# A change to a kernel

A Trainium2 kernel in raw Bass. Each change is traced through the code before it is run; then its result is given, and at the end why.

## The inputs

From the reference program:

~~~python
D_MODEL = 1024
BATCH = 1
SEQ = 1024
DEPTH = 2
N_META = 16
BLOCK_Q = 128
PAD = BLOCK_Q - N_META
HG_WIDTH = D_MODEL // 2
HG_HEADS = 4
HG_DK = HG_WIDTH // HG_HEADS
HG_DV = HG_WIDTH // HG_HEADS
HG_CHUNK = 64
DA_WIDTH = D_MODEL // 4
DA_HEADS = 4
DA_DV = DA_WIDTH // DA_HEADS
DA_DQK = DA_DV // 2
FX_WIDTH = D_MODEL // 4
FX_HEADS = 4
FX_DH = FX_WIDTH // FX_HEADS
MIX_WIDTH = HG_WIDTH + DA_WIDTH + FX_WIDTH
IN_SIZES = (HG_WIDTH, HG_WIDTH, HG_WIDTH, HG_WIDTH,
            DA_WIDTH, DA_WIDTH, DA_WIDTH,
            FX_WIDTH, FX_WIDTH, FX_WIDTH, FX_HEADS)
IN_WIDTH = sum(IN_SIZES)
N_GROUPS = 4
EXPERTS_PER_GROUP = 8
N_EXPERTS = N_GROUPS * EXPERTS_PER_GROUP
TOP_K = 2
D_EXPERT = D_MODEL // 2
MOE_BLOCK = 128
ROPE_THETA = 10000.0
EPS = 1e-6
NEG = -1e30
TINY = 1e-30
kernel_name = "hymba_hgrn2_diff_fox_hmoe"
_drawn_inputs = setup_inputs
def setup_inputs(seed: int = 0) -> dict:
    key = jax.random.key(seed)
    ks = jax.random.split(key, 20)
    nrm = jax.random.normal
    f32 = jnp.float32
    return {
        "x": nrm(ks[0], (BATCH, SEQ, D_MODEL), f32),
        "meta_tokens": nrm(ks[1], (N_META, D_MODEL), f32),
        "norm_mix": 1.0 + 0.02 * nrm(ks[2], (DEPTH, D_MODEL), f32),
        "w_in": nrm(ks[3], (DEPTH, D_MODEL, IN_WIDTH), f32) * D_MODEL ** -0.5,
        "hgrn_lb": 0.5 * nrm(ks[4], (DEPTH, HG_WIDTH), f32),
        "hgrn_norm": 1.0 + 0.02 * nrm(ks[5], (DEPTH, HG_DV), f32),
        "diff_lambda": 0.1 * nrm(ks[6], (DEPTH, 4, DA_DQK), f32),
        "diff_norm": 1.0 + 0.02 * nrm(ks[7], (DEPTH, DA_DV), f32),
        "fox_bias": 3.0 + 0.1 * nrm(ks[8], (DEPTH, FX_HEADS), f32),
        "fox_norm": 1.0 + 0.02 * nrm(ks[9], (DEPTH, FX_DH), f32),
        "w_out": nrm(ks[10], (DEPTH, MIX_WIDTH, D_MODEL), f32) * MIX_WIDTH ** -0.5,
        "norm_ffn": 1.0 + 0.02 * nrm(ks[11], (DEPTH, D_MODEL), f32),
        "w_group": nrm(ks[12], (DEPTH, D_MODEL, N_GROUPS), f32) * D_MODEL ** -0.5,
        "b_group": 0.01 * nrm(ks[13], (DEPTH, N_GROUPS), f32),
        "w_router": nrm(ks[14], (DEPTH, D_MODEL, N_EXPERTS), f32) * D_MODEL ** -0.5,
        "b_router": 0.01 * nrm(ks[15], (DEPTH, N_EXPERTS), f32),
        "w1": nrm(ks[16], (DEPTH, N_EXPERTS, D_MODEL, D_EXPERT), f32) * D_MODEL ** -0.5,
        "w3": nrm(ks[17], (DEPTH, N_EXPERTS, D_MODEL, D_EXPERT), f32) * D_MODEL ** -0.5,
        "w2": nrm(ks[18], (DEPTH, N_EXPERTS, D_EXPERT, D_MODEL), f32) * D_EXPERT ** -0.5,
        "norm_final": 1.0 + 0.02 * nrm(ks[19], (D_MODEL,), f32),
    }
def setup_inputs(seed=0):
    import zlib
    import numpy as np
    out = dict(_drawn_inputs(seed))
    spreads = {}
    factors = {'b_group': 3.755, 'b_router': 3.046, 'norm_final': 2.835}
    for name, (base, spread) in spreads.items():
        noise = np.random.default_rng([zlib.crc32(name.encode()), seed]).standard_normal(out[name].shape)
        drawn = base * np.exp(spread * noise) if base else spread * noise
        out[name] = __import__('jax').numpy.asarray(drawn.astype(out[name].dtype))
    for name, factor in factors.items():
        out[name] = (out[name] * factor).astype(out[name].dtype)
    return out
~~~

## The kernel

This version passes the check below. Parts that the changes do not touch are left out, as marked.

~~~python
import math
from contextlib import ExitStack
import numpy as np
import concourse.bass as bass
from concourse import mybir
F32 = mybir.dt.float32
I32 = mybir.dt.int32
F32R = mybir.dt.float32r
ALU = mybir.AluOpType
ACT = mybir.ActivationFunctionType
AX = mybir.AxisListType
D = 1024
SEQ = 1024
DEPTH = 2
META = 16
L = META + SEQ
P = 128
T = 1 + SEQ // P
KD = D // P
HEADS = 4
HW = 128
AW = 64
DQK = AW // 2
BAND_DA = HEADS * 4 * HW
BAND_FX = BAND_DA + HEADS * 2 * AW
BAND_V = BAND_FX + HEADS * 2 * AW
BAND_FF = BAND_V + 2 * HEADS * AW
GROUPS = 4
PER_GROUP = 8
EXPERTS = GROUPS * PER_GROUP
ROUTES = GROUPS + EXPERTS
F = D // 2
KF = F // P
EPS = 1e-6
TINY = 1e-30
NEG = -1e30
SMALL = P // 2
SPAN = P + SMALL
ROUNDS = EXPERTS
SLOTS = (ROUNDS + 2) * SPAN
assert SLOTS % P == 0 and 2 * L // (SMALL + 1) <= ROUNDS
assert (EXPERTS + (2 * L - EXPERTS) // P + 1) // 2 <= ROUNDS
LEVELS = [64, 32, 16, 8, 4, 2, 1]
NL = len(LEVELS) + 1
PHASES = 8
ONE = 1
def rows(j):
    return META if j == 0 else P
def cols(j):
    return slice(0, META) if j == 0 else slice(META + P * (j - 1), META + P * j)
def chunks(n):
    return [(a, min(a + 512, n)) for a in range(0, n, 512)]
BANK = 512
def side_of(u, j):
    return 0 if u % 2 == 0 else 3 * BANK - (META if j == T - 1 else 0)
def pieces(at, n):
    cuts = [at] + [x for x in range(512, 4096, 512) if at < x < at + n] + [at + n]
    return [(a - at, b - at) for a, b in zip(cuts, cuts[1:])]
def bundles(j):
    return [list(range(i, min(i + 4, j + 1))) for i in range(0, j + 1, 4)]
FIRST = [sum(len(bundles(i)) for i in range(j)) for j in range(T + 1)]
BUNDLES = FIRST[T]
ALL = 2 * HEADS
TILES = ALL * T
TURNS = ALL * BUNDLES
def maps_of(n):
    return 2 if n < HEADS else 1
UNITS = [(n, j, c) for n in range(ALL) for j in range(T) for c in range(maps_of(n))]
LAST = [max(u for u, (n, j, _) in enumerate(UNITS) if n * T + j == t) for t in range(TILES)]
def ahead(t):
    upto = [min(LAST[i] + 2, len(UNITS) - 1) for i in (t - 1, t) if i >= 0]
    return list(range((upto[0] if t else 1) + 1, upto[-1] + 1))
def first_turn(t):
    return t // T * BUNDLES + FIRST[t % T]
CUTS = [(0, 260), (260, 520), (520, 780), (780, L)]
PARTS = len(CUTS)
QA = [0]
QD = [0]
for n_ in range(ALL):
    QA.append(QA[-1] + (3 * PARTS if n_ < HEADS else 2 * PARTS + 1))
    QD.append(QD[-1] + PARTS)
SLOTS_OF = 6
PLAN_DA = {
    0: [["b1@6"], ["d0@2"], ["a2.0@1"], ["e0@6"], ["f0@2"], ["a2.1@1"]],
    1: [["c1@6"], [], ["a2.2@1"], ["d1@6"], [], ["e1@6", "a2.3@1"]],
    2: [["g@4"], ["f1@6"], ["b2@2"], [], [], ["c2@6"]],
    3: [["a3.0@2"], ["d2@6"], [], ["e2@6", "a3.1@2"], [], ["f2@6", "a3.2@2"]],
    4: [[], ["a3.3@2"], [], [], ["b3@6"], []],
    5: [["o@6"], ["a0.0@2+"], ["c3@6"], [], ["d3@6", "a0.1@2+"], []],
    6: [["e3@6"], ["a0.2@2+"], ["f3@6"], [], ["h@6", "a0.3@2+"], []],
    7: [[], ["b0@6+"], [], ["a1.0@6+"], [], ["a1.1@6+"]],
    8: [[], ["a1.2@6+"], [], ["a1.3@6+"], ["c0@2+"], []]}
PLAN_FX = {
    7: [[], ["a0.0@6+"], [], ["a0.1@6+"], [], ["a0.2@6+"]],
    8: [[], ["a0.3@6+"], ["a1.0@2+"], [], ["a1.1@2+"], []],
    0: [[], ["a1.2@2"], [], ["a1.3@2"], [], []],
    1: [["a2.0@6"], [], ["a2.1@6"], [], ["a2.2@6"], []],
    2: [["g@2"], [], ["a2.3@6"], [], [], ["a3.0@2"]],
    3: [[], [], ["a3.1@2"], [], [], []],
    4: [[], ["a3.2@2"], [], [], [], []],
    5: [["a3.3@2"], [], [], [], [], []],
    6: [[], [], ["o@6"], [], ["h@6"], []]}
DURING_V = [[(0, p) for p in now] for now in (
    ["a0@2"], ["b0@7"], ["a1@2"], ["c0@7"], ["d0@2", "b1@7"], ["e0@2"], ["f0@7", "a2@2"], ["c1@7"], ["d1@2", "b2@7"],
    ["e1@2"], ["f1@7", "a3@2"], ["c2@7"], ["d2@2", "b3@7"], ["e2@2"], ["f2@7", "c3@2"], ["d3@7"], ["e3@2"], ["f3@7"])]
DURING_V[15].append((1, "a0@6"))
DURING_V[17].append((1, "b0@5"))
DURING_V += [[(1, "a1@6")]]
def pieces_at(slot):
    n, at = divmod(slot, T * SLOTS_OF)
    j, s = divmod(at, SLOTS_OF)
# ... lines 112 to 114 left out
    for plan in (PLAN_DA, PLAN_FX):
        for piece in plan.get(j, [[]] * SLOTS_OF)[s]:
            target = n + 2 if piece[-1] == "+" else n + 1
            piece = piece.rstrip("+")
            if piece[0] in "ohg":
                mine = (n >= 1 or piece[0] != "g") and (plan is PLAN_DA) == (n + 1 < HEADS)
            else:
                mine = target < ALL and (plan is PLAN_DA) == (target < HEADS)
            if mine:
                out.append((n - 1 if piece[0] == "g" else n if piece[0] in "oh" else target, piece))
    return out
class Steps:
    def __init__(self, engine, semaphore, every, base=0):
        self.engine, self.semaphore, self.every, self.base = engine, semaphore, every, ONE + base
    def begin(self, turn):
        self.turn, self.n = turn, 0
        self.last = (self.semaphore, self.base + turn * self.every)
    def made(self, instruction):
        self.n += 1
        instruction.then_inc(self.semaphore, 1)
        self.last = (self.semaphore, self.base + self.turn * self.every + self.n)
    def after(self, semaphore, value):
        self.last = (semaphore, ONE + value)
    def settle(self):
        self.engine.wait_ge(*self.last)
    def end(self):
        assert self.n == self.every, (self.semaphore, self.n, self.every)
def build(nc, A, out, stop=PHASES, depth=DEPTH):
    nc.disable_value_cache = True
    with ExitStack() as ctx:
        def sb(name, shape, dt=F32):
            return ctx.enter_context(nc.sbuf_tensor(name, shape, dt))
        from_one = []
        def signal(name):
            return ctx.enter_context(nc.semaphore(name))
        def sem(name):
            from_one.append(signal(name))
            return from_one[-1]
        h = sb("h", [P, T, D])
        ident = sb("ident", [P, P])
        causal = sb("causal", [P, P])
        with nc.sbuf_tensor("gamma", [P, D], F32) as gamma:
# ... lines 157 to 185 left out
        ARENA = 41456
        with nc.sbuf_tensor("arena", [P, ARENA], F32) as arena:
            pass
        SCRATCH = KD * L + T * D
        ROUNDED = 9 * L + 2 * P + 3 * L
        below = sb("below", [P, SCRATCH])
        rounded = sb("rounded", [P, ROUNDED], F32R)
# ... lines 193 to 196 left out
            def __init__(self, at):
                self.at = at
            def take(self, *shape, parts=P):
                n = int(np.prod(shape))
                assert self.at + n <= ARENA - P, (self.at + n, ARENA)
                v = arena[0:parts, self.at:self.at + n]
                self.at += n
                if len(shape) == 2:
                    v = v.rearrange("p (a b) -> p a b", a=shape[0])
                if len(shape) == 3:
                    v = v.rearrange("p (a b c) -> p a b c", a=shape[0], b=shape[1])
                return v
        HGRN_LOADS = 2 * KD * 2 * HW + NL * P + L
# ... lines 210 to 216 left out
        QK = s.take(len(LEVELS), L)
# ... lines 218 to 224 left out
        AT = s.take(2, P)
        KtT = s.take(2, P)
        S = s.take(2, P)
# ... lines 228 to 234 left out
        def operands_of(n):
            return sets[(n + 1) % 2]
# ... lines 237 to 242 left out
        DK = rounded[:, at:at + L]
# ... lines 244 to 253 left out
        V = s.take(T, 2 * HEADS * AW)
        WT = s.take(3, 512)
# ... lines 256 to 258 left out
        SK, SQ = cos, sin
        swap = s.take(P)
        w_ff = s.take(KD, HEADS)
        fx_c = s.take(1 + 1 + HEADS)
        OT = s.take(4 * P + META)
        twice = s.take(AW)
        ah = s.take(T, AW)
        rinv_a = s.take(2, 2 * T)
        w_qk = [mix[:, 0:KD, D - 2 * P + b * P:D - P + b * P] for b in range(2)]
        def weights_in(n, j, c):
            t = n * T + j
            if n < HEADS:
                return powers[3] if c else powers[t % 3]
            return powers[(0, 3, 1, 2)[(t - HEADS * T) % 4]]
        def turned_out(j):
            if j == 0:
                return OT[0:AW, 4 * P:4 * P + META]
            return OT[:, (j - 1) % 4 * P:(j - 1) % 4 * P + P]
        def fold_of(kind):
            return {"o": range(0, 1), "h": range(1, 5), "g": range(5, T)}[kind]
# ... lines 279 to 305 left out
        E = [s.take(T, EXPERTS), s.take(T, EXPERTS)]
# ... lines 307 to 332 left out
        after = s.take(ROUNDS)
# ... lines 334 to 343 left out
        XT = s.take(KD, P)
        XS = s.take(KD, SMALL)
        sg = s.take(F)
        G = s.take(F)
        GT = s.take(KF, P)
        yb = s.take(2, D)
        assert s.at <= SCRATCH
        s = Place(SCRATCH)
        W2.append(s.take(KF, D))
        W1.append(s.take(KD, F))
        W3.append(s.take(KD, F))
        W2.append(s.take(KF, D))
        s = Place(SCRATCH + HGRN_LOADS)
        ya = s.take(2 * (T - 1), D).rearrange("p (j k) d -> p j k d", k=2)
        assert s.at + D <= ARENA - P
        ps = ctx.enter_context(nc.psum_tensor("ps", [P, 8, 512], F32))
        flat = ps[:, :, :].rearrange("p b n -> p (b n)")
        bigps = [flat[:, 0:1536], flat[:, 1536:3072]]
        xg = nc.dram_tensor("xg", (SLOTS, D), F32, kind="Internal").ap()
        decay_rows = nc.dram_tensor("decay_rows", (2, HEADS, L), F32, kind="Internal").ap()
        met, passed = signal("met"), signal("passed")
        s_start, s_par, s_x0 = signal("s_start"), signal("s_par"), signal("s_x0")
        s_init, s_initd = signal("s_init"), signal("s_initd")
        s_zero, s_zfill = signal("s_zero"), signal("s_zfill")
        s_gamma, s_clean = signal("s_gamma"), signal("s_clean")
        v_own = sem("v_own")
        n_rstd, n_u, n_tp, n_ua, n_uv, n_act = [], [], [], [], [], []
        for which in ("mixn", "ffnn", "last"):
            n_rstd.append(sem(which + "_rstd"))
            n_u.append(sem(which + "_u"))
            n_act.append(sem(which + "_act"))
            if which != "last":
                n_tp.append(sem(which + "_tp"))
                n_ua.append(sem(which + "_ua"))
                n_uv.append(sem(which + "_uv"))
        h_const, h_wfq, h_wig = signal("h_const"), signal("h_wfq"), signal("h_wig")
        h_f, h_q, h_ig, h_igc = sem("h_f"), sem("h_q"), sem("h_ig"), sem("h_igc")
        h_gexp, h_clamped, h_logf, h_diff = sem("h_gexp"), sem("h_clamped"), sem("h_logf"), sem("h_diff")
        h_decay, h_factor, h_glast = sem("h_decay"), sem("h_factor"), sem("h_glast")
        h_lvl, h_at, h_ktT, h_ktTc = sem("h_lvl"), sem("h_at"), sem("h_ktT"), sem("h_ktTc")
        h_o, h_oc, h_ds, h_S = sem("h_o"), sem("h_oc"), sem("h_ds"), sem("h_S")
        h_eg, h_ss, h_rstd, h_out = sem("h_eg"), sem("h_ss"), sem("h_rstd"), sem("h_out")
        h_v, h_a = sem("h_v"), sem("h_a")
        t_w = [signal("t_w0"), signal("t_w1")]
        t_proj, t_raw, t_perm, t_rot = sem("t_proj"), sem("t_raw"), sem("t_perm"), sem("t_rot")
        t_parts, t_rep, t_qa, t_qd = sem("t_parts"), sem("t_rep"), sem("t_qa"), sem("t_qd")
        t_dk, t_dec = sem("t_dk"), signal("t_dec")
        t_S, t_max, t_P, t_W = sem("t_S"), sem("t_max"), sem("t_P"), sem("t_W")
        t_T, t_WT, t_pv, t_oc = sem("t_T"), sem("t_WT"), sem("t_pv"), sem("t_oc")
        t_ss, t_rstd, t_out = sem("t_ss"), sem("t_rstd"), sem("t_out")
        t_row, t_ah = sem("t_row"), sem("t_ah")
        t_v, t_a = sem("t_v"), sem("t_a")
        v_w, v_t, v_p, v_c = signal("v_w"), signal("v_t"), sem("v_p"), sem("v_c")
        f_w, f_st = signal("f_w"), signal("f_st")
        f_p, f_x, f_act, f_d = (sem(n) for n in ("f_p", "f_x", "f_act", "f_d"))
        p_w = signal("p_w")
        p_tp, p_ta, p_tv, p_mm, p_h = (sem(n) for n in ("p_tp", "p_ta", "p_tv", "p_mm", "p_h"))
        r_w, r_sc, r_done = signal("r_w"), signal("r_sc"), sem("r_done")
        r_turn = sem("r_turn")
        r_lg, r_v, r_exp, r_m, r_rank, r_cnt, r_dest, r_A, r_tot = (sem(n) for n in (
            "r_lg", "r_v", "r_exp", "r_m", "r_rank", "r_cnt", "r_dest", "r_A", "r_tot"))
        m_x = [signal("m_x0"), signal("m_x1")]
        m_w13 = [signal("m_w13_0"), signal("m_w13_1")]
        m_w2 = [signal("m_w2_0"), signal("m_w2_1")]
        m_xt, m_xtc, m_h, m_e, m_v, m_g, m_gt, m_gtc, m_ya, m_yv = (sem(n) for n in (
            "m_xt", "m_xtc", "m_h", "m_e", "m_v", "m_g", "m_gt", "m_gtc", "m_ya", "m_yv"))
        m_up, m_y = [sem("m_up0"), sem("m_up1")], [sem("m_y0"), sem("m_y1")]
        m_out = [signal("m_out0"), signal("m_out1")]
        c_y = [signal(f"c_y{n}") for n in range(T // 2 + 1)]
        c_h = sem("c_h")
        s_store = signal("s_store")
        block = ctx.enter_context(nc.Block())
        ENG = 5
        def wait_alone(engine, semaphore, value):
            engine.wait_ge(semaphore, value)
            engine.sem_inc(passed, 1)
        def all_met(layer, phase):
            return layer * ((PHASES - 1) * ENG - 1) + (phase + 1) * ENG - 1
        def meet(engine, layer, phase):
            engine.sem_inc(passed, 1)
            engine.drain().then_inc(met, 1)
            wait_alone(engine, met, all_met(layer, phase))
        CLEANS = 9
        @block.sync
        def _(sp):
            def load_gamma(row):
                sp.dma_start(gamma[:, :], row.partition_broadcast(P)).then_inc(s_gamma, 16)
            sp.dma_start(ident[:, :], A["c_ident"]).then_inc(s_start, 16)
            sp.dma_start(h[0:META, 0, :], A["meta_tokens"]).then_inc(s_x0, 16)
# ... lines 433 to 445 left out
            with sp.Fori(0, depth) as layer:
                load_gamma(A["norm_mix"][layer])
                if stop > 1:
                    w = A["w_in"][layer].rearrange("(p k) c -> p k c", k=KD)
                    sp.dma_start(w_fq, w[:, :, 0:2 * HW]).then_inc(h_wfq, 16)
                    sp.dma_start(w_ig, w[:, :, 2 * HW:4 * HW]).then_inc(h_wig, 16)
                    sp.dma_start(masks, A["c_masks"]).then_inc(h_const, 16)
                    sp.dma_start(reset, A["c_reset"].partition_broadcast(P)).then_inc(h_const, 16)
                meet(sp, layer, 0)
                if stop > 1:
                    def load_qk(n):
                        b = n % 2 if n < HEADS + 2 else 1
                        at = BAND_DA + n * 2 * AW
                        w = A["w_in"][layer].rearrange("(p k) c -> p k c", k=KD)
                        sp.dma_start(w_qk[b], w[:, :, at:at + 2 * AW]).then_inc(t_w[b], 16)
                    load_qk(0)
                    load_qk(1)
                    with sp.Fori(1, HEADS) as head:
                        t = layer * HEADS + head
                        w = A["w_in"][layer].rearrange("(p k) c -> p k c", k=KD)
                        wait_alone(sp, h_q, ONE + t)
# ... lines 467 to 475 left out
                if stop > 2:
# ... lines 477 to 480 left out
                    for n in (2, 3, 4, 5):
                        wait_alone(sp, t_proj, ONE + layer * ALL * PARTS + (n - 1) * PARTS)
                        load_qk(n)
                    wait_alone(sp, f_st, layer * 32 + 32)
                    wait_alone(sp, t_dk, ONE + layer * 3 + 2)
                    for head in range(HEADS):
                        rows_of = decay_rows[0:2, head:head + 1].rearrange("a h n -> a (h n)")
                        sp.dma_start(SK[32 * head + 2:32 * head + 4], rows_of).then_inc(t_dec, 16)
                        sp.dma_start(SQ[32 * head:32 * head + 2], rows_of).then_inc(t_dec, 16)
                    wait_alone(sp, t_dk, ONE + layer * 3 + 3)
                    for n in (6, 7):
                        wait_alone(sp, t_proj, ONE + layer * ALL * PARTS + n * PARTS)
                        load_qk(n)
                    load_gamma(A["norm_ffn"][layer])
                    wait_alone(sp, t_proj, ONE + layer * ALL * PARTS + ALL * PARTS)
                    sp.dma_start(w_o, A["w_out"][layer].rearrange("(k p) c -> p k c", p=P)).then_inc(p_w, 16)
                    meet(sp, layer, 2)
                    meet(sp, layer, 3)
                if stop > 5:
                    sp.dma_start(w_r, A["w_route"][layer].rearrange("(p k) c -> p k c", k=KD)).then_inc(r_w, 16)
                    sp.dma_start(b_r, A["b_route"][layer].partition_broadcast(P)).then_inc(r_w, 16)
                    for dst, src in ((earlier, "c_earlier"), (valid, "c_valid"), (first4, "c_first4"), (first8, "c_first8"),
                                     (blk_no, "c_blk_no")):
                        sp.dma_start(dst, A[src]).then_inc(r_w, 16)
# ... lines 505 to 536 left out
        def _(act):
            nc.scalar.preload_act_table_set("natural_log_exp_and_others")
            steps = [Steps(act, n_act[0], 2 * T), Steps(act, n_act[1], 2 * T), Steps(act, n_act[2], 2 * (T - 1))]
            def norm_stats(which, turn, j, count=T, first=0):
                r, st = rows(j), steps[which]
                st.made(act.activation(junk[which][0:r], h[0:r, j, :], ACT.Square, accum_out=ss[0:r, j:j + 1]))
                st.settle()
                st.made(act.activation(lnss[0:r, j:j + 1], ss[0:r, j:j + 1], ACT.Ln, bias=eps[0:r, :],
                                       scale=1.0 / D))
                st.settle()
                act.activation(rstd[0:r, j:j + 1], lnss[0:r, j:j + 1], ACT.Exp, scale=-0.5)\
                   .then_inc(n_rstd[which], 1)
            def norm_copy(which, turn, j):
                r = rows(j)
                act.wait_ge(n_tp[which], ONE + turn * 2 * T + 2 * j + 1)
                act.activation((uT, uT2)[which][:, 0:4, cols(j)], ps[:, 2, :].rearrange("p (k n) -> p k n", k=4)[:, :, 0:r],
                               ACT.Copy).then_inc(n_ua[which], 1)
# ... lines 554 to 558 left out
            def piece_act(layer, n, piece):
# ... lines 560 to 562 left out
                x = int(piece[1])
                (lo, hi), H0 = CUTS[x], layer * ALL * PARTS
                ops, done = operands_of(n), layer * QA[ALL] + QA[n]
                if kind == "a" and n < HEADS:
                    act.wait_ge(t_proj, ONE + H0 + n * PARTS + x + 1)
                    act.wait_ge(t_parts, ONE + layer * HEADS * PARTS + n * PARTS + x)
                    act.activation(raw[:, 0:hi - lo], ps[:, bank, 0:hi - lo], ACT.Copy).then_inc(t_raw, 1)
                elif kind == "a":
                    act.wait_ge(t_proj, ONE + H0 + n * PARTS + x + 1)
                    act.activation(ops[1][AW:2 * AW, lo:hi], ps[AW:2 * AW, bank, 0:hi - lo], ACT.Copy).then_inc(t_qa, 1)
                    act.wait_ge(t_qa, ONE + done + 2 * x + 1)
                    act.activation(ops[1][0:AW, lo:hi], ops[1].bitcast(F32)[AW:2 * AW, lo:hi], ACT.Copy)\
                       .then_inc(t_qa, 1)
                else:
                    g = "cde".index(kind)
                    act.wait_ge(t_rep, ONE + layer * HEADS * 4 * PARTS + n * 4 * PARTS + 4 * x + g + 1)
                    act.activation(ops[g][:, lo:hi], ps[:, bank, 0:hi - lo], ACT.Copy).then_inc(t_qa, 1)
            def during_act(layer, at):
                for n, piece in DURING_V[at - 1] if at else []:
                    piece_act(layer, n, piece)
            def pieces_act(layer, slot):
                for n, piece in pieces_at(slot - 1):
                    piece_act(layer, n, piece)
            def decay_act(layer, n):
                act.wait_ge(t_dec, layer * 2 * HEADS * 16 + 2 * HEADS * 16)
                act.activation(operands_of(n)[3], SQ, ACT.Copy, scale=fx_c[:, 2 + n - HEADS:3 + n - HEADS])\
                   .then_inc(t_qa, 1)
            def attend_act(layer):
                U0, G0, J0 = layer * len(UNITS), layer * TURNS, layer * TILES
                def exps(u):
                    n, j, c = UNITS[u]
                    t, r, wide_, side, at = n * T + j, rows(j), META + P * j, side_of(u, j), 2 * j + c
                    act.wait_ge(t_max, ONE + U0 + u + 1)
                    if c == 0 and t >= 3:
                        act.wait_ge(t_T, ONE + G0 + first_turn(t - 2 if t <= HEADS * T else t - 3))
                    act.activation(weights_in(n, j, c)[0:r, 0:wide_], flat[0:r, side:side + wide_], ACT.Exp,
                                   bias=negmax[0:r, at:at + 1], accum_out=rowsum[0:r, at:at + 1]).then_inc(t_P, 1)
                def turned(t, b):
                    n, j = divmod(t, T)
                    g, tiles, r = first_turn(t) + b, bundles(j)[b], rows(j)
                    act.wait_ge(t_T, ONE + G0 + g + 1)
                    if g >= 3:
                        act.wait_ge(t_pv, ONE + G0 + g - 2)
                    wide_ = r if j == 0 else P * len(tiles)
                    act.activation(WT[0:r, g % 3, 0:wide_], ps[0:r, 5, 0:wide_], ACT.Copy).then_inc(t_WT, 1)
                def copy_out(t):
                    n, j = divmod(t, T)
                    at = t % 2 * P
                    act.wait_ge(t_pv, ONE + G0 + first_turn(t + 1))
                    done = (layer * ALL + n) * 3
                    if j == 0 and n:
                        act.wait_ge(t_row, ONE + done - 2)
                    if j == 1:
                        act.wait_ge(t_row, ONE + done)
                    if j == 5:
                        act.wait_ge(t_row, ONE + done + 2)
                    act.activation(turned_out(j), ps[0:P if j else AW, 7, at:at + rows(j)], ACT.Copy).then_inc(t_oc, 1)
                exps(0)
                exps(1)
                for t in range(TILES + 2):
                    n, j = divmod(t, T)
                    slot = t * SLOTS_OF
                    if j == 4 and 1 <= n < ALL:
                        head_rstd(t_ss, t_a, t_rstd, layer * ALL + n - 1, AW)
                    new = ahead(t) if t < TILES else []
                    late = new[1:] if n < HEADS and j == T - 2 else []
                    mine = 1 <= t <= TILES and (t - 1) // T < HEADS
                    parts_ = len(bundles((t - 1) % T)) if mine else 0
                    if new:
# ... lines 632 to 642 left out
                    pieces_act(layer, slot + 3)
                    if parts_ > 1:
                        turned(t - 1, 1)
                    pieces_act(layer, slot + 4)
                    if parts_ > 2:
                        turned(t - 1, 2)
                    for u in late:
                        exps(u)
                    pieces_act(layer, slot + 5)
                    if HEADS - 1 <= n < ALL - 1 and j == (6 if n < HEADS else 5):
                        decay_act(layer, n + 1)
                head_rstd(t_ss, t_a, t_rstd, layer * ALL + ALL - 1, AW)
            def head_rstd(ready, own, done, turn, width):
                act.wait_ge(ready, ONE + turn + 1)
                act.activation(lnss[:, :], ss[:, :], ACT.Ln, bias=eps[:, :], scale=1.0 / width).then_inc(own, 1)
                act.wait_ge(own, ONE + turn + 1)
                act.activation(rstd[:, :], lnss[:, :], ACT.Exp, scale=-0.5).then_inc(done, 1)
            with act.Fori(0, depth) as layer:
                act.wait_ge(s_x0, 16 * T)
# ... lines 662 to 675 left out
                        def copy_ig(j):
                            r = rows(j)
                            act.wait_ge(h_ig, ONE + t * T + j + 1)
                            if j == 0:
                                act.wait_ge(h_o, ONE + t * T)
                                act.wait_ge(h_ds, ONE + t * (T - 1))
                                act.wait_ge(h_out, ONE + t)
                            act.activation(ig[0:r, j, :], ps[0:r, 6 + j % 2, 0:2 * HW], ACT.Copy).then_inc(h_igc, 1)
# ... lines 684 to 721 left out
                    def copy_v(j):
                        act.wait_ge(v_p, ONE + layer * T + j + 1)
                        act.activation(V[0:rows(j), j, :], ps[0:rows(j), 3 + j % 2, :], ACT.Copy).then_inc(v_c, 1)
# ... lines 725 to 744 left out
                    def copy_mT(j):
                        act.wait_ge(p_tp, ONE + layer * 2 * T + 2 * j + 1)
                        act.wait_ge(p_mm, ONE + layer * T + max(j - 1, 0))
                        act.activation(mT[:, j % 2, 0:4, 0:rows(j)],
                                       ps[:, 6, :].rearrange("p (k n) -> p k n", k=4)[:, :, 0:rows(j)],
                                       ACT.Copy).then_inc(p_ta, 1)
# ... lines 751 to 833 left out
        def _(pe):
            def norm_turn(which, turn, j):
                pe.wait_ge(n_u[which], ONE + turn * T + j + 1)
                pe.wait_ge(n_ua[which], ONE + turn * T + j)
                pe.wait_ge(n_uv[which], ONE + turn * T + j)
                for k in range(KD):
                    bank = 2 if k < 4 else 5
                    mm = pe.transpose(ps[:, bank, (k % 4) * P:(k % 4 + 1) * P], mix[:, j, k * P:(k + 1) * P],
                                      ident[:, :])
                    if k % 4 == 3:
                        mm.then_inc(n_tp[which], 1)
            pe.wait_ge(s_start, 16)
            def project(dst, w, lo, hi):
                for a, b in chunks(L):
                    for k in range(KD):
                        mm = pe.matmul(dst[0:hi - lo, a:b], w[:, k, lo:hi], uT[:, k, a:b],
                                       start=(k == 0), stop=(k == KD - 1))
                return mm
            pending = {bank: [] for bank in range(8)}
            scored = {}
            def take_bank(bank):
                for semaphore, value in pending[bank]:
                    wait_alone(pe, semaphore, value)
                pending[bank] = []
            def piece_pe(layer, n, piece):
# ... lines 859 to 871 left out
                    mm.then_inc(t_row, 1)
                    pending[bank] = [(t_ah, ONE + (layer * ALL + n) * 3 + "ohg".index(kind) + 1)]
                    return
                x = int(piece[1])
                (lo, hi), ops = CUTS[x], operands_of(n)
                H0 = layer * HEADS * PARTS + n * PARTS
                out = ps[:, bank, 0:hi - lo]
                if kind == "a":
                    part = [2 * int(piece[3]), 2 * int(piece[3]) + 1] if piece[2] == "." else range(KD)
                    b = n % 2 if n < HEADS + 2 else 1
                    nth = n // 2 + 1 if n < HEADS + 2 else n - 2
                    if x == 0 and 0 in part:
                        pe.wait_ge(t_w[b], layer * (48 if b == 0 else 80) + nth * 16)
                    for k in part:
                        mm = pe.matmul(out, w_qk[b][:, k, :], uT[:, k, lo:hi], start=(k == 0), stop=(k == KD - 1),
                                       skip_group_check=True)
                    if KD - 1 not in part:
                        return
                    mm.then_inc(t_proj, 1)
                    if n < HEADS:
                        pending[bank] = [(t_raw, ONE + H0 + x + 1)]
                    else:
# ... lines 894 to 899 left out
                else:
                    g = "cdef".index(kind)
                    if g == 0:
                        pe.wait_ge(t_parts, ONE + H0 + x + 1)
                    pe.matmul(out, sel[:, 2 * g, :], xh[(n * PARTS + x) % 2][:, 0:hi - lo], start=True, stop=False)
                    pe.matmul(out, sel[:, 2 * g + 1, :], xl[(n * PARTS + x) % 2][:, 0:hi - lo], start=False, stop=True)\
                      .then_inc(t_rep, 1)
                    if kind == "f":
                        pending[bank] = [(t_qd, ONE + layer * QD[ALL] + QD[n] + x + 1)]
                    else:
                        pending[bank] = [(t_qa, ONE + layer * QA[ALL] + QA[n] + 3 * x + g + 1)]
            def during_pe(layer, at):
                for n, piece in DURING_V[at]:
                    piece_pe(layer, n, piece)
            def pieces_pe(layer, slot):
                for n, piece in pieces_at(slot):
                    piece_pe(layer, n, piece)
            def attend_pe(layer):
                U0, G0, J0 = layer * len(UNITS), layer * TURNS, layer * TILES
                def scores(u):
                    n, j, c = UNITS[u]
                    r, wide_, side, ops = rows(j), META + P * j, side_of(u, j), operands_of(n)
                    if j == 0 and c == 0:
                        pe.wait_ge(t_qa, ONE + layer * QA[ALL] + QA[n + 1])
                        pe.wait_ge(t_qd, ONE + layer * QD[ALL] + QD[n + 1])
                    if n == HEADS and j == 0:
                        pe.wait_ge(t_dk, ONE + layer * 3 + 3)
                    for bank in range(side // BANK, (side + wide_ - 1) // BANK + 1):
                        take_bank(bank)
                        scored[bank] = u
                    if u >= 2:
                        pe.wait_ge(t_P, ONE + U0 + u - (0 if j == T - 1 and c == 1 else 1))
                    pairs_ = [(ops[2 * c], ops[2 * c + 1])] if n < HEADS else \
                        [(ops[0], ops[1]), (ops[0], ops[2]), (ops[3], DK)]
# ... lines 934 to 961 left out
                def outputs(t, b):
                    n, j = divmod(t, T)
                    g, r, at = first_turn(t) + b, rows(j), t % 2 * P
                    wait_alone(pe, t_WT, ONE + G0 + g + 1)
                    if b == 0 and t:
                        wait_alone(pe, t_oc, ONE + J0 + t)
                    for m, i in enumerate(bundles(j)[b]):
                        half = i % 2 * AW
                        mm = pe.matmul(ps[half:half + AW, 7, at:at + r], V[0:rows(i), i, n * AW:(n + 1) * AW],
                                       WT[0:rows(i), g % 3, m * P:m * P + r], start=(i < 2), stop=(i >= j - 1),
                                       skip_group_check=True)
                    mm.then_inc(t_pv, 1)
# ... lines 974 to 976 left out
                for t in range(TILES + 2):
                    n, j = divmod(t, T)
                    slot = t * SLOTS_OF
                    new = ahead(t) if t < TILES else []
                    late = new[1:] if n < HEADS and j == T - 2 else []
                    parts_ = len(bundles((t - 1) % T)) if 1 <= t <= TILES else 0
                    if new:
# ... lines 984 to 1006 left out
            with pe.Fori(0, depth) as layer:
# ... lines 1008 to 1099 left out
                    def turn_mix(j):
                        r = rows(j)
                        pe.wait_ge(p_ta, ONE + layer * T + j)
                        pe.wait_ge(p_tv, ONE + layer * T + j)
                        for k in range(KD):
                            mm = pe.transpose(ps[:, 6 + k // 4, (k % 4) * P:(k % 4 + 1) * P],
                                              mix[:, j, k * P:(k + 1) * P], ident[:, :])
                            if k % 4 == 3:
                                mm.then_inc(p_tp, 1)
# ... lines 1109 to 1127 left out
                if stop > 5:
# ... lines 1129 to 1144 left out
                    W = T * EXPERTS
# ... lines 1146 to 1155 left out
                    def turn_big(lo, hi):
                        for c in range(lo, hi):
                            mm = pe.transpose(ps[:, 5 + c // 4, (c % 4) * P:(c % 4 + 1) * P],
                                              xb[:, 0, c * P:(c + 1) * P], ident[:, :])
                        mm.then_inc(m_xt, 1)
# ... lines 1161 to 1276 left out
        def _(v):
            def norm_apply(which, turn, j, count=T):
                r = rows(j)
                v.wait_ge(n_rstd[which], ONE + turn * T + j + (1 if which < 2 else 0))
                perm = "p (n k) -> p k n"
                v.scalar_tensor_tensor(
                    out=mix[0:r, j, :].rearrange("p (k n) -> p k n", k=KD) if which < 2 else mix[0:r, j, :],
                    in0=h[0:r, j, :].rearrange(perm, k=KD) if which < 2 else h[0:r, j, :],
                    scalar=rstd[0:r, j:j + 1],
                    in1=gamma[0:r, :].rearrange(perm, k=KD) if which < 2 else gamma[0:r, :],
                    op0=ALU.mult, op1=ALU.mult).then_inc(n_u[which], 1)
            def norm_copy(which, turn, j):
                v.wait_ge(n_tp[which], ONE + turn * 2 * T + 2 * j + 2)
                v.tensor_copy((uT, uT2)[which][:, 4:8, cols(j)], ps[:, 5, :].rearrange("p (k n) -> p k n", k=4)[:, :, 0:rows(j)])\
                 .then_inc(n_uv[which], 1)
# ... lines 1292 to 1338 left out
            def squares(st, x, sq, ready, turn):
                st.settle()
                st.made(v.tensor_tensor(sq, x, x, ALU.mult))
                st.settle()
                v.tensor_reduce(ss[:, :], sq, AX.X, ALU.add).then_inc(ready, 1)
                st.after(ready, turn + 1)
            def piece_dve(layer, n, piece):
                kind, bank = piece[0], int(piece[-1])
                if kind in "cde" or piece[2:4] in (".0", ".1", ".2"):
                    return
                if kind in "ohg":
                    tiles, scale = fold_of(kind), rinv_a[:, n % 2, 0:2 * T:2]
                    first, count, done = tiles[0], len(tiles), (layer * ALL + n) * 3 + "ohg".index(kind) + 1
                    v.wait_ge(t_row, ONE + done)
                    if kind == "o":
                        v.tensor_scalar(ah[0:META, 0, :], ps[0:META, bank, 0:AW], scale[0:META, 0:1], None, ALU.mult)\
                         .then_inc(t_ah, 1)
                    else:
                        v.tensor_tensor(ah[:, first:first + count, :],
                                        ps[:, bank, 0:count * AW].rearrange("p (j w) -> p j w", w=AW),
                                        scale[:, first:first + count].unsqueeze(2).to_broadcast([P, count, AW]), ALU.mult)\
                         .then_inc(t_ah, 1)
                    return
                x = int(piece[1])
                (lo, hi), st, ops = CUTS[x], ats, operands_of(n)
                g = n * PARTS + x
                wide_, H0 = hi - lo, layer * HEADS * PARTS + n * PARTS
                if kind == "b":
                    v.wait_ge(t_perm, ONE + H0 + x + 1)
                    if g:
                        v.wait_ge(t_rep, ONE + layer * HEADS * 4 * PARTS + 4 * (g - 1))
                    v.tensor_tensor(rot[g % 2][:, 0:wide_], ps[:, bank, 0:wide_], sin[:, lo:hi], ALU.mult)\
                     .then_inc(t_rot, 1)
# ... lines 1372 to 1375 left out
                elif kind == "f":
                    v.wait_ge(t_rep, ONE + 4 * H0 + 4 * x + 4)
                    v.tensor_copy(ops[3][:, lo:hi], ps[:, bank, 0:wide_]).then_inc(t_qd, 1)
                elif kind == "a" and n >= HEADS:
                    v.wait_ge(t_proj, ONE + layer * ALL * PARTS + n * PARTS + x + 1)
                    st.made(v.tensor_scalar(ops[0][0:AW, lo:hi], ps[0:AW, bank, 0:wide_], AW ** -0.5, None, ALU.mult))
                    st.settle()
# ... lines 1383 to 1390 left out
            def split_dve(layer, n, piece):
                if piece[0] != "b":
                    return
                x, st = int(piece[1]), ats
                wide_, g = CUTS[x][1] - CUTS[x][0], n * PARTS + x
                st.settle()
                st.made(v.tensor_copy(xh[g % 2][:, 0:wide_], raw[:, 0:wide_]))
                st.settle()
                v.tensor_tensor(xl[g % 2][:, 0:wide_], raw[:, 0:wide_], xh[g % 2].bitcast(F32)[:, 0:wide_], ALU.subtract)\
                 .then_inc(t_parts, 1)
            def during_dve(layer, at):
                for n, piece in DURING_V[at - 2] if at >= 2 else []:
                    split_dve(layer, n, piece)
                for n, piece in DURING_V[at - 1] if 1 <= at <= len(DURING_V) else []:
                    piece_dve(layer, n, piece)
            def pieces_dve(layer, slot):
                for n, piece in pieces_at(slot - 2):
                    split_dve(layer, n, piece)
                for n, piece in pieces_at(slot - 1):
                    piece_dve(layer, n, piece)
            def attend_dve(layer):
                U0, G0, J0, st = layer * len(UNITS), layer * TURNS, layer * TILES, ats
                def peak(u):
                    n, j, c = UNITS[u]
                    r, wide_, side, at = rows(j), META + P * j, side_of(u, j), 2 * j + c
                    v.wait_ge(t_S, ONE + U0 + u + 1)
                    v.tensor_reduce(negmax[0:r, at:at + 1], flat[0:r, side:side + wide_], AX.X, ALU.max, negate=True)\
                     .then_inc(t_max, 1)
# ... lines 1419 to 1432 left out
                def turned(t, b):
                    n, j = divmod(t, T)
                    g, tiles, r = first_turn(t) + b, bundles(j)[b], rows(j)
                    v.wait_ge(t_T, ONE + G0 + g + 1)
                    v.wait_ge(t_pv, ONE + G0 + g - 2)
                    wide_ = r if j == 0 else P * len(tiles)
                    v.tensor_copy(WT[0:r, g % 3, 0:wide_], ps[0:r, 5, 0:wide_]).then_inc(t_WT, 1)
                def mixed(n):
                    at = 4 * HW + n * AW
                    return mix[:, :, at:at + AW]
                def finish_squares(n):
                    v.wait_ge(t_ah, ONE + (layer * ALL + n + 1) * 3)
                    if n >= HEADS:
                        v.wait_ge(t_proj, ONE + layer * ALL * PARTS + min(n + 2, ALL) * PARTS)
                    st.made(v.tensor_tensor(mixed(n), ah, ah, ALU.mult))
                    st.settle()
                    v.tensor_reduce(ss[:, :], mixed(n), AX.X, ALU.add).then_inc(t_ss, 1)
                    st.after(t_ss, layer * ALL + n + 1)
                def finish(n):
                    v.wait_ge(t_rstd, ONE + layer * ALL + n + 1)
                    gains = gain_da if n < HEADS else gain_fx
                    st.made(v.tensor_tensor(ah, ah, rstd[:, :].unsqueeze(2).to_broadcast([P, T, AW]),
                                            ALU.mult))
                    st.settle()
                    v.tensor_tensor(mixed(n), ah, gains[:, bass.ds(layer, 1), :].to_broadcast([P, T, AW]),
                                    ALU.mult).then_inc(t_out, 1)
                peak(0)
                peak(1)
                for t in range(TILES + 1):
                    n, j = divmod(t, T)
                    slot = t * SLOTS_OF
                    new = ahead(t) if t < TILES else []
                    late = new[1:] if n < HEADS and j == T - 2 else []
                    mine = t >= 1 and (t - 1) // T >= HEADS
                    parts_ = len(bundles((t - 1) % T)) if mine else 0
# ... lines 1468 to 1498 left out
                    if n == HEADS - 1 and j == 5:
                        v.wait_ge(t_rep, ONE + (layer + 1) * HEADS * 4 * PARTS)
                        v.wait_ge(t_dec, layer * 2 * HEADS * 16 + 2 * HEADS * 16)
                        v.tensor_copy(DK, SK).then_inc(t_dk, 1)
                piece_dve(layer, ALL - 1, "g@6")
                finish_squares(ALL - 1)
                finish(ALL - 1)
                v.wait_ge(t_out, ONE + layer * ALL + ALL)
            with v.Fori(0, depth) as layer:
                v.wait_ge(s_gamma, layer * 32 + 16)
# ... lines 1509 to 1514 left out
                if stop > 1:
# ... lines 1516 to 1519 left out
                    with v.Fori(0, HEADS) as head:
# ... lines 1521 to 1544 left out
                        def halves(x, li, part):
                            n = LEVELS[li]
                            lo = 0 if n < META else META
                            return x[:, lo:L].rearrange("p (b s n) -> p b s n", s=2, n=n)[:, :, part, :]
                        def differences(i):
                            X = hX[i % 2]
# ... lines 1551 to 1568 left out
                        def factors(i):
                            X = hX[i % 2]
# ... lines 1571 to 1586 left out
                        def within(j):
                            r = rows(j)
                            v.wait_ge(h_lvl, ONE + t * T + j + 1)
                            lo = 0 if j else sum(n >= META for n in LEVELS)
                            A_ = bigps[j % 2][0:r, 0:NL * P].rearrange("p (l n) -> p l n", l=NL)[:, lo:NL, 0:r]
                            hg.made(v.tensor_tensor(A_, A_, masks[0:r, lo:NL, 0:r], ALU.mult))
                            hg.settle()
                            v.wait_ge(h_o, ONE + t * T + max(j - 1, 0))
                            v.tensor_reduce(AT[0:r, j % 2, 0:r], A_.rearrange("p l n -> p n l"), AX.X, ALU.add)\
                             .then_inc(h_at, 1)
                            hg.after(h_at, t * T + j + 1)
# ... lines 1598 to 1665 left out
                    def copy_mT(j):
                        v.wait_ge(p_tp, ONE + layer * 2 * T + 2 * j + 2)
                        v.wait_ge(p_mm, ONE + layer * T + max(j - 1, 0))
                        v.tensor_copy(mT[:, j % 2, 4:8, 0:rows(j)],
                                      ps[:, 7, :].rearrange("p (k n) -> p k n", k=4)[:, :, 0:rows(j)])\
                         .then_inc(p_tv, 1)
# ... lines 1672 to 1687 left out
                    def do(ins):
                        rs.made(ins)
                        rs.settle()
                    def first_max(x, m, order, t_, o_, n):
                        do(v.tensor_reduce(m, x, AX.X, ALU.max))
                        do(v.tensor_tensor(t_, x, m.unsqueeze(2).to_broadcast([P, T, n]), ALU.is_ge))
                        do(v.tensor_tensor(t_, t_, order.unsqueeze(1).to_broadcast([P, T, n]), ALU.mult))
                        do(v.tensor_reduce(tm, t_, AX.X, ALU.max))
                        do(v.tensor_tensor(o_, t_, tm.unsqueeze(2).to_broadcast([P, T, n]), ALU.is_ge))
# ... lines 1697 to 1778 left out
                    def over(x):
                        return x.unsqueeze(1).to_broadcast([P, T, EXPERTS])
# ... lines 1781 to 1797 left out
                    def expert_of(out, ends, number):
                        do(v.tensor_tensor(cmp[0:1], ends[0:1].unsqueeze(1).to_broadcast([1, ROUNDS, EXPERTS]),
                                           number[0:1].unsqueeze(2).to_broadcast([1, ROUNDS, EXPERTS]), ALU.is_le))
                        do(v.tensor_reduce(out[0:1], cmp[0:1], AX.X, ALU.add))
# ... lines 1802 to 1882 left out
def constants():
# ... lines 1884 to 1928 left out
    c["c_first4"] = np.tile(np.arange(GROUPS, 0, -1, dtype=f), (P, 1))
    c["c_first8"] = np.tile(np.arange(PER_GROUP, 0, -1, dtype=f), (P, 1))
    c["c_blk_no"] = np.tile(np.arange(ROUNDS, dtype=f), (P, 1))
# ... lines 1932 to 1953 left out
def kernel(**inputs):
    import concourse.bacc as bacc
    from concourse.bass_utils import run_bass_kernel_spmd
    arrays = layout({k: np.asarray(v) for k, v in inputs.items()})
    arrays.update(constants())
    nc = bacc.Bacc("TRN2", target_bir_lowering=False, num_devices=1)
    args = {k: nc.dram_tensor(k, v.shape, mybir.dt.from_np(v.dtype), kind="ExternalInput").ap()
            for k, v in arrays.items()}
    out = nc.dram_tensor("out", (1, SEQ, D), F32, kind="ExternalOutput").ap()
    build(nc, args, out)
    r = run_bass_kernel_spmd(nc, [arrays], core_ids=[0])
    return r.results[0]["out"]
~~~

## The check

Each version is built for the chip and then run in the instruction-level simulator with its race detector on. The run must end, and the outputs must be finite and agree with the reference within bounds. A version can fail by a data race, a semaphore race, a deadlock, NaN or inf, wrong values, a read of memory that it has not written, or a refusal by the build. The simulator fills memory that was never written with NaN and refuses most reads of bytes that still belong to an earlier tile.

## Change 1, to the kernel above

~~~diff
--- before.py
+++ after.py
@@ -91,15 +91,15 @@
     7: [[], ["b0@6+"], [], ["a1.0@6+"], [], ["a1.1@6+"]],
     8: [[], ["a1.2@6+"], [], ["a1.3@6+"], ["c0@2+"], []]}
 PLAN_FX = {
-    7: [[], ["a0.0@6+"], [], ["a0.1@6+"], [], ["a0.2@6+"]],
-    8: [[], ["a0.3@6+"], ["a1.0@2+"], [], ["a1.1@2+"], []],
-    0: [[], ["a1.2@2"], [], ["a1.3@2"], [], []],
-    1: [["a2.0@6"], [], ["a2.1@6"], [], ["a2.2@6"], []],
-    2: [["g@2"], [], ["a2.3@6"], [], [], ["a3.0@2"]],
-    3: [[], [], ["a3.1@2"], [], [], []],
-    4: [[], ["a3.2@2"], [], [], [], []],
-    5: [["a3.3@2"], [], [], [], [], []],
-    6: [[], [], ["o@6"], [], ["h@6"], []]}
+    6: [["a3.3@6"], [], [], ["h@6"], [], ["a0.0@6+"]],
+    7: [[], ["a0.1@6+"], [], ["a0.2@6+"], [], []],
+    8: [["a0.3@6+"], [], ["a1.0@2+"], [], ["a1.1@2+"], []],
+    0: [[], ["a1.2@2"], [], [], ["a1.3@2"], []],
+    1: [[], ["a2.0@6"], [], [], ["a2.1@6"], []],
+    2: [["g@2"], [], ["a2.2@6"], [], [], []],
+    3: [[], ["a2.3@6"], [], [], [], []],
+    4: [[], ["a3.0@6"], [], [], ["a3.1@6"], []],
+    5: [[], ["o@2"], ["a3.2@6"], [], [], []]}
 DURING_V = [[(0, p) for p in now] for now in (
     ["a0@2"], ["b0@7"], ["a1@2"], ["c0@7"], ["d0@2", "b1@7"], ["e0@2"], ["f0@7", "a2@2"], ["c1@7"], ["d1@2", "b2@7"],
     ["e1@2"], ["f1@7", "a3@2"], ["c2@7"], ["d2@2", "b3@7"], ["e2@2"], ["f2@7", "c3@2"], ["d3@7"], ["e3@2"], ["f3@7"])]
@@ -265,6 +265,9 @@
         ah = s.take(T, AW)
         rinv_a = s.take(2, 2 * T)
         w_qk = [mix[:, 0:KD, D - 2 * P + b * P:D - P + b * P] for b in range(2)]
+        w_qk.append(gamma[:, :].rearrange("p (k c) -> p k c", k=KD))
+        def weights_of(n):
+            return 2 if n == ALL - 2 else n % 2
         def weights_in(n, j, c):
             t = n * T + j
             if n < HEADS:
@@ -384,7 +387,7 @@
         h_o, h_oc, h_ds, h_S = sem("h_o"), sem("h_oc"), sem("h_ds"), sem("h_S")
         h_eg, h_ss, h_rstd, h_out = sem("h_eg"), sem("h_ss"), sem("h_rstd"), sem("h_out")
         h_v, h_a = sem("h_v"), sem("h_a")
-        t_w = [signal("t_w0"), signal("t_w1")]
+        t_w = [signal("t_w0"), signal("t_w1"), signal("t_w2")]
         t_proj, t_raw, t_perm, t_rot = sem("t_proj"), sem("t_raw"), sem("t_perm"), sem("t_rot")
         t_parts, t_rep, t_qa, t_qd = sem("t_parts"), sem("t_rep"), sem("t_qa"), sem("t_qd")
         t_dk, t_dec = sem("t_dk"), signal("t_dec")
@@ -454,7 +457,7 @@
                 meet(sp, layer, 0)
                 if stop > 1:
                     def load_qk(n):
-                        b = n % 2 if n < HEADS + 2 else 1
+                        b = weights_of(n)
                         at = BAND_DA + n * 2 * AW
                         w = A["w_in"][layer].rearrange("(p k) c -> p k c", k=KD)
                         sp.dma_start(w_qk[b], w[:, :, at:at + 2 * AW]).then_inc(t_w[b], 16)
@@ -488,11 +491,12 @@
                         sp.dma_start(SK[32 * head + 2:32 * head + 4], rows_of).then_inc(t_dec, 16)
                         sp.dma_start(SQ[32 * head:32 * head + 2], rows_of).then_inc(t_dec, 16)
                     wait_alone(sp, t_dk, ONE + layer * 3 + 3)
-                    for n in (6, 7):
-                        wait_alone(sp, t_proj, ONE + layer * ALL * PARTS + n * PARTS)
-                        load_qk(n)
+                    wait_alone(sp, t_rep, ONE + (layer + 1) * HEADS * 4 * PARTS)
+                    load_qk(6)
+                    wait_alone(sp, t_proj, ONE + layer * ALL * PARTS + 6 * PARTS)
+                    load_qk(7)
+                    wait_alone(sp, t_proj, ONE + layer * ALL * PARTS + ALL * PARTS)
                     load_gamma(A["norm_ffn"][layer])
-                    wait_alone(sp, t_proj, ONE + layer * ALL * PARTS + ALL * PARTS)
                     sp.dma_start(w_o, A["w_out"][layer].rearrange("(k p) c -> p k c", p=P)).then_inc(p_w, 16)
                     meet(sp, layer, 2)
                     meet(sp, layer, 3)
@@ -878,10 +882,10 @@
                 out = ps[:, bank, 0:hi - lo]
                 if kind == "a":
                     part = [2 * int(piece[3]), 2 * int(piece[3]) + 1] if piece[2] == "." else range(KD)
-                    b = n % 2 if n < HEADS + 2 else 1
-                    nth = n // 2 + 1 if n < HEADS + 2 else n - 2
+                    b = weights_of(n)
+                    nth = 1 if b == 2 else n // 2 + 1
                     if x == 0 and 0 in part:
-                        pe.wait_ge(t_w[b], layer * (48 if b == 0 else 80) + nth * 16)
+                        pe.wait_ge(t_w[b], layer * (48, 64, 16)[b] + nth * 16)
                     for k in part:
                         mm = pe.matmul(out, w_qk[b][:, k, :], uT[:, k, lo:hi], start=(k == 0), stop=(k == KD - 1),
                                        skip_group_check=True)
@@ -1351,6 +1355,7 @@
                     first, count, done = tiles[0], len(tiles), (layer * ALL + n) * 3 + "ohg".index(kind) + 1
                     v.wait_ge(t_row, ONE + done)
                     if kind == "o":
+                        v.wait_ge(t_out, ONE + layer * ALL + n)
                         v.tensor_scalar(ah[0:META, 0, :], ps[0:META, bank, 0:AW], scale[0:META, 0:1], None, ALU.mult)\
                          .then_inc(t_ah, 1)
                     else:
~~~

### Trace

1. The hunks in order.
- `PLAN_FX` is re-timed: row 6 gains `a3.3@6` and `a0.0@6+`, `o` moves from bank 6 to bank 2 at row 5, and `a2`/`a3` move. PSUM banks 2 and 6; `t_proj`, `t_qa`, `t_row`, `t_ah`.
- A third `w_qk` is added, a view of `gamma`, with `weights_of`.
- `t_w` gains the signal `t_w2`.
- `load_qk` takes its buffer from `weights_of`.
- The SP tail adds a `t_rep` wait, loads heads 6 and 7 and loads gamma after them.
- PE's `t_w` wait values change.
- DVE `o` gains a wait on `t_out`.

2. Do the load counts agree? Buffer 0 serves heads 0, 2, 4: 48 per layer. Buffer 1 serves 1, 3, 5, 7: 64. Buffer 2 serves head 6: 16. `nth` gives 1, 2, 3; then 1 to 4; then 1. In layer 1, head 7 waits for 64 + 64 = 128, which is the eighth load of buffer 1. Closed by `layer * (48, 64, 16)[b] + nth * 16`.

3. Are the weight buffers free when loaded? Head 5 loads after four heads are projected, so head 3 has left buffer 1. Head 7 waits for `6 * PARTS`, so head 5 has left it. `finish_squares(4)` writes mix columns 768 to 832, inside buffer 0, and waits for six heads; heads 0, 2, 4 are its only users. `finish_squares(6)` writes inside buffer 1 and waits for all eight. These close.

4. Is gamma free for head 6? The view is 8 × 128 = 1024 columns, the size of `gamma`. What else shares that space is declared in left-out lines. The new `t_rep` wait covers all DA replication matmuls, and `load_gamma` now follows `ALL * PARTS`, so head 6's reads end before the overwrite. The printed lines show no fault; the alias is not guessed at. PE reads only after `t_w[2]`, and SP reaches that load after the third `t_dk`, made at head 3, row 5, well before head 4, row 6. The SP tail has three `wait_alone` calls before and after the change, so `passed` keeps its count.

5. Banks. `a0` holds bank 6 from row 6 s5 to row 8 s0. At n=2 the DA plan uses bank 6 at row 6 s4 (`h`) and then not again, since its later "+" pieces target head 4 and are dropped. At n≥3, `a3.3` is at row 6 s0, `h` at s3, `a0.0` at s5: disjoint. `o@2` is at row 5 s1, while FX scores for tile 8 reach bank 2 in iteration 6, where `take_bank(bank)` applies its pending wait. The order `o`, `h`, `g` is kept, so the `t_row` counts keep their meaning.

6. Can the new `t_out` wait block DVE on itself? It needs `finish(n-1)`, whose place is in left-out lines. The DA plan already puts `o` at row 5 s0, and ACT's `head_rstd` runs at `j == 4`. Whether `finish` precedes row 5 s2 for FX heads is not printed, so this stays a small open risk of deadlock.

7. Does early `a0.3` overwrite operands in use? Heads n and n+2 share a set. For a DA head the last scores are the late unit in iteration 7, and for an FX head they are in iteration 6. `a0.3` is issued at row 8 s0. The Trainium skill states that matmuls complete in program order, so `t_proj` from `a0.3` implies those scores have ended. This closes.

8. Do the `t_qa` values still mean what ACT's waits assume? An FX head makes `2 * PARTS + 1` = 9 increments: two per `a` piece and one from `decay_act`. The second copy waits for `ONE + done + 2 * x + 1`, and reads `ops[1].bitcast(F32)[AW:2 * AW, lo:hi]`, which the copy just before it wrote. For x = 3 that is `ONE + done + 7`: six from pieces 0 to 2, and the seventh must be the first copy of piece 3. So the decay increment must come after piece 3.

9. When does decay run? The printed line is `if HEADS - 1 <= n < ALL - 1 and j == (6 if n < HEADS else 5):`, followed by `decay_act(layer, n + 1)`, after `pieces_act(layer, slot + 5)`.
- n=3, target 4: decay is at the end of iteration row 6. `a3.3` is at PE row 6 s0, and ACT handles `pieces_at(slot - 1)`, hence at row 6 s1. Piece 3 precedes decay; correct.
- n=4, target 5: t = 41 is row 5, and decay comes at its end. ACT's latest slot there is 251, which takes pieces of slot 250. The new `a3.3` is slot 42 × 6 = 252, so ACT reaches it at slot 253, after decay.
- Before the change `a3.3` was at row 5 s0, slot 246, handled at 247, before decay.

10. Follow target 5 by value. After `a0`, `a1`, `a2`: `done + 6`. Decay completes: `done + 7`. ACT then issues piece 3's first copy (rows 64 to 127, columns 780 to 1040), which will make `done + 8`. The next line waits for `done + 7`, already reached through decay. The second copy therefore starts with nothing ordering it after the first copy's writes.

11. Could something else order the pair? They are adjacent on ACT, and the only wait between them is the one now met early. The Trainium skill calls ACT a strict FIFO, which is issue order; its Vector engine page reports a ScalarE accumulator output read stale by the next op without a semaphore. The kernel's own same-engine waits, such as `st.settle()` between Square and Ln, follow that rule. Heads 6 and 7 (n=5, n=6) repeat the fault, in both layers. Final totals still reach 9, so scores do not hang.

12. Weighing. The write and read of `ops[1]` columns 780 to 1040 are unordered on every schedule, first at head 5's piece 3. The hidden place of `finish` is only a possible deadlock; weights, banks and gamma closed on the printed lines. The forecast is a data race on ScalarE, from a `t_qa` wait met by the decay increment.

Verdict before the run: it fails with a data race (chance of passing: 6 in 100).

### Result

The version failed with a data race.

~~~text
RaceCondition: Single-core race (core 0)
READ(rounded) without proper synchronization with prior op WRITE(rounded) which is Activation instruction #498, but this READ is only synchronized with Activation instructions through #495.
Prior Instruction I-4057 : ACT Activation wait:S[t_proj]>=R[Activation_tmp_4054] out=[dt.float32r@rounded_set+816924:[[12736, 64], [1, 260]]] in=[dt.float32@ps_set+265216:[[4096, 64], [1, 260]], 0, 1, 0] func=ActivationFunctionType.Copy  update:S[t_qa]++1
Current Instruction I-4063 : ACT Activation wait:S[t_qa]>=R[Activation_tmp_4060] out=[dt.float32r@rounded_set+1820:[[12736, 64], [1, 260]]] in=[dt.float32@rounded_set+816924:[[12736, 64], [1, 260]], 0, 1, 0] func=ActivationFunctionType.Copy  update:S[t_qa]++1
~~~

## Trying a fix

Steps 9 to 11 found it: I-4057 is piece 3's first copy, I-4063 the second, over `[1, 260]` at offset 1820, columns 780 to 1040 of `ops[1]`. `decay_act` must follow piece 3; delaying it to row 6 keeps the new `PLAN_FX`.

~~~diff
--- before.py
+++ after.py
@@ -654,5 +654,5 @@
                         exps(u)
                     pieces_act(layer, slot + 5)
-                    if HEADS - 1 <= n < ALL - 1 and j == (6 if n < HEADS else 5):
+                    if HEADS - 1 <= n < ALL - 1 and j == 6:
                         decay_act(layer, n + 1)
                 head_rstd(t_ss, t_a, t_rstd, layer * ALL + ALL - 1, AW)
~~~

ACT handles `a3.3` at row 6, slot 1, and decay at that row's end, so `done + 7` can only be the first copy. The total stays 9. FX scores of the next head are first asked for at row 7, after decay, so no circular wait appears there, as already at n = 3. The remaining risk is a deadlock from the new `t_out` wait or the earlier `h`, whose partners are in left-out lines. That risk looks modest. Chance of passing: 83 in 100.

The patched version passed the check.

The run confirms the moved decay and, for the simulator, ends the `t_out` and `h` deadlock doubt; the patched version was not run on a chip. The patch cures the fault: nothing of the change is undone and no wait is added. It gives up one row of slack, since for n = 4 to 6 decay now ends row 6 and the next head's scores come at row 7. The `gamma` view and the `t_out` wait passed along with it, and no run tested either alone.

## Why change 1 failed

A count on a shared semaphore names an instruction only if no other increment can supply it. The Trainium skill's Vector engine page treats a same-engine read-after-write without a semaphore as unsafe and measured it on trn2, on ScalarE only for an accumulator output. On a chip the pair must be treated as unsafe; whether these copies give stale columns was not measured. Before, `a3.3@2` at row 5 slot 0 preceded decay.

The trace in hindsight. The forecast was right. Steps 8 to 10 decided it and hold: slot 252 against decay after slot 251, and the wait value `done` + 7. Step 4 left the aliasing of `gamma` open and step 6 left the place of `finish` open, both on left-out lines. The patched version keeps the gamma view and the `t_out` wait, so its pass settles both doubts for the simulator and nothing about the chip. Step 12 said too much in calling `gamma` closed on the printed lines, since step 4 had left its aliasing open.

To carry over. When a schedule change moves one of several producers that each add 1 to the same semaphore, recount every wait on it: an increment that the wait does not count is safe only if it is ordered after the wait, or after the increments that the wait counts.
